# A change to a kernel

A Trainium2 kernel in Tile for eight cores. Each change is traced through the code before it is run; then its result is given, and at the end why.

## The inputs

From the reference program:

~~~python
D_MODEL = 1024
BATCH = 1
SEQ = 1024
DEPTH = 1
CHUNK = 64
QBLK = 128
N_MEM = 256
HEAD_DIM = 64
FOX_HEADS = 8
FOX_W = FOX_HEADS * HEAD_DIM
SWA_HEADS = 8
SWA_KV_HEADS = 2
SWA_Q_W = SWA_HEADS * HEAD_DIM
SWA_KV_W = SWA_KV_HEADS * HEAD_DIM
WINDOW = 128
WINDOW_CHUNKS = WINDOW // CHUNK
MEM_HEADS = 4
MEM_HEAD_DIM = 128
MEM_W = MEM_HEADS * MEM_HEAD_DIM
N_BRANCH = 3
ROPE_THETA = 10000.0
D_FF = ((8 * D_MODEL + 3 * 256 - 1) // (3 * 256)) * 256
EPS = 1e-6
IN_SPLITS = (FOX_W, FOX_W, FOX_W, FOX_HEADS, SWA_Q_W, SWA_KV_W, SWA_KV_W, MEM_W, N_BRANCH * D_MODEL)
D_IN = sum(IN_SPLITS)
kernel_name = 'hybrid_fox_swa_memxattn_gated_block'
_drawn_inputs = setup_float32
def setup_float32(seed: int = 0) -> dict:
    key = jax.random.key(0)
    ks = jax.random.split(key, 20)
    f32 = jnp.float32
    def nrm(k, shape, fan_in):
        return jax.random.normal(k, shape, f32) * (fan_in ** -0.5)
    def gain(k, dim):
        return 1.0 + 0.05 * jax.random.normal(k, (DEPTH, dim), f32)
    return {
        'x': jax.random.normal(ks[0], (BATCH, SEQ, D_MODEL), f32),
        'mem': jax.random.normal(ks[1], (BATCH, N_MEM, D_MODEL), f32),
        'g_mix_pre': gain(ks[2], D_MODEL),
        'g_mix_post': gain(ks[3], D_MODEL),
        'w_in': nrm(ks[4], (DEPTH, D_MODEL, D_IN), D_MODEL),
        'b_fgate': 3.0 + 0.5 * jax.random.normal(ks[5], (DEPTH, FOX_HEADS), f32),
        'b_branch': 0.02 * jax.random.normal(ks[6], (DEPTH, N_BRANCH * D_MODEL), f32),
        'sinks': 0.5 * jax.random.normal(ks[7], (DEPTH, SWA_HEADS), f32),
        'g_mem': gain(ks[8], D_MODEL),
        'w_mem_kv': nrm(ks[9], (DEPTH, D_MODEL, 2 * MEM_W), D_MODEL),
        'w_o_fox': nrm(ks[10], (DEPTH, FOX_W, D_MODEL), FOX_W),
        'w_o_swa': nrm(ks[11], (DEPTH, SWA_Q_W, D_MODEL), SWA_Q_W),
        'w_o_mem': nrm(ks[12], (DEPTH, MEM_W, D_MODEL), MEM_W),
        'w_out': nrm(ks[13], (DEPTH, D_MODEL, D_MODEL), D_MODEL),
        'g_ffn_pre': gain(ks[14], D_MODEL),
        'g_ffn_post': gain(ks[15], D_MODEL),
        'w_ffn_in': nrm(ks[16], (DEPTH, D_MODEL, 2 * D_FF), D_MODEL),
        'w_ffn_out': nrm(ks[17], (DEPTH, D_FF, D_MODEL), D_FF),
    }
def setup_float32(seed=0):
    import zlib
    import numpy as np
    out = dict(_drawn_inputs(seed))
    spreads = {}
    factors = {'b_branch': 8.0, 'sinks': 64.0, 'g_mem': 2.951}
    for name, (base, spread) in spreads.items():
        noise = np.random.default_rng([zlib.crc32(name.encode()), seed]).standard_normal(out[name].shape)
        drawn = base * np.exp(spread * noise) if base else spread * noise
        out[name] = __import__('jax').numpy.asarray(drawn.astype(out[name].dtype))
    for name, factor in factors.items():
        out[name] = (out[name] * factor).astype(out[name].dtype)
    return out
def setup_inputs():
    return {k: jnp.asarray(v).astype(jnp.bfloat16) for k, v in setup_float32(0).items()}
~~~

## The kernel

This version passes the check below.

~~~python
import numpy as np
import ml_dtypes
import concourse.bass as bass
from concourse import mybir
from concourse.kernels.custom_comms.operand import get_peer_info
from concourse.libnrt import PhysicalAddress, logical_to_physical_core_id
bf = mybir.dt.bfloat16
f32 = mybir.dt.float32
A = mybir.ActivationFunctionType
OP = mybir.AluOpType
X = mybir.AxisListType.X
DATA = mybir.DependencyInfo(mybir.DependencyClass.Sync, mybir.DependencyReason.DATA)
G8 = [list(range(8))]
D, S, M, FF = 1024, 1024, 256, 2816
NEG = -1e30
O_FQ, O_FK, O_FV, O_FL, O_SQ, O_SK, O_SV, O_MQ, O_GL = 0, 512, 1024, 1536, 1544, 2056, 2184, 2312, 2824
def input_shard_spec():
    return {"x": (None, ("core_a", "core_b", "hbm"), None)}
def _consts():
    b = np.zeros((128, 512), np.float32)
    b[:, 0:128] = np.eye(128)
    q = np.arange(128)
    b[:, 128:256] = np.where(q[None, :] <= q[:, None], 0.0, NEG)
    b[:, 256:384] = np.where(q[:, None] <= q[None, :], 0.0, NEG)
    for o in (0, 64):
        for i in range(32):
            b[o + 32 + i, 384 + o + i] = -1.0
            b[o + i, 384 + o + 32 + i] = 1.0
    inv = np.float32(10000.0) ** (-np.arange(32, dtype=np.float32) / np.float32(32))
    ang = np.arange(S, dtype=np.float32)[None, :] * inv[:, None].astype(np.float32)
    cs = np.concatenate([np.tile(np.cos(ang), (4, 1)), np.tile(np.sin(ang), (4, 1))], axis=1)
    t = np.zeros((128, 256), np.float32)
    t[:, 0:128] = (q[:, None] <= q[None, :]).astype(np.float32)
    t[:, 128:256] = 1.0
    return b.astype(ml_dtypes.bfloat16), cs.astype(ml_dtypes.bfloat16), t
def kernel(tc, ins, outs):
    nc = tc.nc
    PE, V, ACT, POOL, SP = nc.tensor, nc.vector, nc.scalar, nc.gpsimd, nc.sync
    out = outs[0][0]
    w_in = ins["w_in"][0].rearrange("(k p) c -> p k c", p=128)
    w_mkv = ins["w_mem_kv"][0].rearrange("(k p) c -> p k c", p=128)
    w_out_d = ins["w_out"][0].rearrange("(k p) c -> p k c", p=128)
    w_fi_d = ins["w_ffn_in"][0].rearrange("(k p) c -> p k c", p=128)
    w_fo_d = ins["w_ffn_out"][0].rearrange("(j p) c -> p j c", p=128)
    x_d, mem_d = ins["x"][0], ins["mem"][0]
    cb_np, cs_np, tri_np = _consts()
    cb_d, cs_d, tri_d = nc.inline_tensor(cb_np, "cb"), nc.inline_tensor(cs_np, "cs"), nc.inline_tensor(tri_np, "tri")
    pid = nc.partition_id()
    P = tc.sbuf_pool(name="persist", bufs=1)
    pp = P.__enter__()
    PS = tc.psum_pool(name="psum", bufs=1)
    ps = PS.__enter__()
    BUFS = {"s": 3, "p": 1, "o": 1, "b": 1, "m": 1, "g": 1}
    def bank(tag, name, shape=(128, 512), dt=f32):
        return ps.tile(list(shape), dt, name=name, tag=tag, bufs=BUFS[tag])
    def pt(name, shape, dt=bf):
        return pp.tile(list(shape), dt, name=name, tag=name)
    W = tc.sbuf_pool(name="wo", bufs=1, side="right")
    wp = W.__enter__()
    def wt(name, shape, dt=bf):
        return wp.tile(list(shape), dt, name=name, tag=name)
    recv_a = wt("recv_a", [128, 8, 128])
    recv_m = wt("recv_m", [128, 8, 128])
    recv_g = wt("recv_g", [128, 8, 3, 128])
    cb = pt("cb", [128, 512])
    ident, maskq, perm = cb[:, 0:128], cb[:, 128:256], cb[:, 384:512]
    eps, ones = pt("eps", [128, 1], f32), pt("ones", [128, 128])
    V.memset(eps[:], 1e-6)
    V.memset(ones[:], 1.0 / 1024)
    ACT.preload_act_table_set("natural_log_exp_and_others")
    gvec = pt("gvec", [128, 5, 8])
    gv32 = pt("gv32", [128, 5, 8], f32)
    small, sm32 = pt("small", [128, 2]), pt("sm32", [128, 2], f32)
    x_own = pt("x_own", [128, D])
    xT = pt("xT", [128, 8, 128])
    NP = 4
    wfi = [pt(f"wfi{g}", [128, 8, 2, 256]) for g in range(NP)]
    EP = tc.sbuf_pool(name="early", bufs=1)
    ep = EP.__enter__()
    def et(name, shape, dt=bf):
        return ep.tile(list(shape), dt, name=name, tag=name)
    def k2(name, shape, dt=bf):
        return ep.tile(list(shape), dt, name=name, tag="k2", bufs=14)
    W3 = [128, 8, 128]
    junk = [k2(f"junk{b}", [128, D]) for b in range(2)]
    xs0 = k2("xs0", [128, D])
    wB, wA = k2("wB", W3), k2("wA", W3)
    mb_ = [k2(f"memx{b}", [128, D]) for b in range(2)]
    xs_ = [xs0] + [k2(f"xs{b}", [128, D]) for b in (1, 2)]
    rA, rB = k2("rA", [128, S]), k2("rB", [128, S])
    wMK, wMV, wMQ = k2("wMK", W3), k2("wMV", W3), k2("wMQ", W3)
    cs, wV, tri = et("cs", [128, 2048]), et("wV", [128, 8, 130]), et("tri", [128, 256], f32)
    fq, fk, vf = et("fq", [128, S]), et("fk", [128, S]), et("vf", [128, 8, 65])
    oof, send_f = et("oof", [128, 8, 64]), et("send_f", [64, 8, 128])
    sq, sk, skx = et("sq", [128, S]), et("sk", [128, S]), et("skx", [128, S])
    vs, vsx = et("vs", [128, 8, 65]), et("vsx", [128, 8, 65])
    memT, kmT, vm = et("memT", [128, 8, M]), et("kmT", [128, M]), et("vm", [128, 2, 129])
    mqT, om = et("mqT", [128, 512]), et("om", [128, 4, 128])
    hs = et("hs", [128, 4, 2, 128])
    hT = [et(f"hT{c}", [128, 8, 2, 128]) for c in range(4)]
    wG, bg, bg32 = et("wG", [128, 8, 384]), et("bg", [128, 3]), et("bg32", [128, 3], f32)
    gz = [et(f"gz{i}", [128, S]) for i in range(3)]
    CC = tc.collective(replica_groups=G8, shared_outs=[t[:] for t in hT] + [recv_a[:], recv_m[:], recv_g[:]], sems=10)
    cc = CC.__enter__()
    *s_h, s_fox, s_swa, s_mem, s_g0, s_g1, s_g2 = cc.sems
    s_gate = (s_g0, s_g1, s_g2)
    kvh, mh, qhalf = pid // 4, pid // 2, pid % 2
    def load_g(i, n):
        SP.dma_start(out=gvec[:, i, :], in_=ins[n][0].rearrange("(k p) -> p k", p=128))
        (POOL if i else V).tensor_copy(gv32[:, i, :], gvec[:, i, :])
    SP.dma_start(out=x_own[:], in_=x_d)
    ACT.dma_start(out=cb[:], in_=cb_d[:, :])
    load_g(0, "g_mix_pre")
    for o, c in ((0, O_FQ), (64, O_FK)):
        SP.dma_start(out=wB[:, :, o:o + 64], in_=w_in[:, :, bass.ds(pid * 64 + c, 64)])
    SP.dma_start(out=wA[:, :, 0:64], in_=w_in[:, :, bass.ds(pid * 64 + O_SQ, 64)])
    SP.dma_start(out=wA[:, :, 64:128], in_=w_in[:, :, bass.ds(kvh * 64 + O_SK, 64)])
    POOL.memset(fq[64:67, :], 1.0)
    for t in (vf, vs, vsx):
        POOL.memset(t[:, :, 64:65], 1.0)
    POOL.memset(vm[:, :, 128:129], 1.0)
    lfp, one8 = et("lfp", [128, 8], f32), et("one8", [128, 8], f32)
    POOL.memset(lfp[:], 0.0)
    POOL.memset(one8[:], 1.0)
    def rstd(src, dst, n, name):
        l = pp.tile([128, n], f32, name="lr" + name, tag="lr", bufs=4)
        ACT.activation(l[:], src, A.Ln, bias=eps[:])
        return ACT.activation(dst, l[:], A.Exp, scale=-0.5)
    ms2_, ms, r = et("msx2", [128, 2], f32), et("msx", [128, 1], f32), et("rx", [128, 1], f32)
    ACT.activation(junk[0][:, 0:512], x_own[:, 0:512], A.Square, scale=1.0 / 32, accum_out=ms2_[:, 0:1])
    V.tensor_tensor_reduce(junk[1][:, 512:1024], x_own[:, 512:1024], x_own[:, 512:1024], 1.0 / 1024, 0.0, OP.mult, OP.add, ms2_[:, 1:2])
    V.tensor_tensor(ms[:], ms2_[:, 0:1], ms2_[:, 1:2], op=OP.add)
    rstd(ms[:], r[:], 1, "x")
    for c in range(2):
        V.tensor_scalar(xs_[0][:, 512 * c:512 * c + 512], x_own[:, 512 * c:512 * c + 512], r[:], None, op0=OP.mult)
    i_h = []
    for c in range(4):
        if c % 2 == 0:
            tp = bank("po"[c // 2], "tp", (128, 4, 128), bf)
        for kk in range(2):
            k = 2 * c + kk
            PE.transpose(tp[:, k % 4, :], xs_[0][:, k * 128:(k + 1) * 128], ident)
        for kk in range(2):
            k = 2 * c + kk
            if k % 2 == 0:
                V.tensor_scalar(hs[:, c, kk, :], tp[:, k % 4, :], gv32[:, 0, k:k + 1], None, op0=OP.mult)
            else:
                ACT.activation(hs[:, c, kk, :], tp[:, k % 4, :], A.Copy, scale=gv32[:, 0, k:k + 1])
        i_h.append(cc.remote_dma_broadcast_einops(hT[c][:], hs[:, c], remote_sem=s_h[c], repeat="R p k f -> S p R k f"))
    for c in range(4):
        cc.wait_inc(s_h[c], i_h[c], acquire=[hT[c][:]])
    def hcols(k, h):
        return hT[k // 2][:, 4 * h:4 * h + 4, k % 2, :]
    first = SP.dma_start(out=wV[:, :, 0:64], in_=w_in[:, :, bass.ds(pid * 64 + O_FV, 64)])
    tc.add_manual_dep(first.ins, cc.last_trigger.ins.name, DATA, reason="sends first")
    with tc.issue_after(first.ins):
        SP.dma_start(out=wV[:, :, 64:128], in_=w_in[:, :, bass.ds(kvh * 64 + O_SV, 64)])
        SP.dma_start(out=wV[:, :, 128:129], in_=w_in[:, :, bass.ds(pid + O_FL, 1)])
        SP.dma_start(out=small[:, 0:1], in_=ins["b_fgate"][0, bass.ds(pid, 1)].partition_broadcast(128))
        SP.dma_start(out=small[:, 1:2], in_=ins["sinks"][0, bass.ds(pid, 1)].partition_broadcast(128))
        SP.dma_start(out=bg[:], in_=ins["b_branch"][0, bass.ds(pid * 384, 384)].rearrange("(i p) -> p i", p=128))
        SP.dma_start(out=cs[:], in_=cs_d[:, :])
        SP.dma_start(out=tri[:], in_=tri_d[:, :])
        SP.dma_start(out=wG[:], in_=w_in[:, :, bass.ds(pid * 384 + O_GL, 384)])
        SP.dma_start(out=wMQ[:], in_=w_in[:, :, bass.ds(mh * 128 + O_MQ, 128)])
        for b in range(2):
            SP.dma_start(out=mb_[b][:], in_=mem_d[b * 128:(b + 1) * 128, :])
        load_g(1, "g_mem")
        SP.dma_start(out=wMK[:], in_=w_mkv[:, :, bass.ds(mh * 128, 128)])
        SP.dma_start(out=wMV[:], in_=w_mkv[:, :, bass.ds(mh * 128 + 512, 128)])
        w_fs, w_m, w_o = wt("w_fs", [128, 8, D]), wt("w_m", [128, 4, D]), wt("w_o", [128, 8, D])
        for h in range(2):
            sl = slice(h * 512, h * 512 + 512)
            SP.dma_start(out=w_fs[0:64, :, sl], in_=ins["w_o_fox"][0].rearrange("(r p) c -> p r c", p=64)[:, :, sl])
            SP.dma_start(out=w_fs[64:128, :, sl], in_=ins["w_o_swa"][0].rearrange("(r p) c -> p r c", p=64)[:, :, sl])
            SP.dma_start(out=w_m[:, :, sl], in_=ins["w_o_mem"][0].rearrange("(r p) c -> p r c", p=128)[:, :, sl])
        load_g(2, "g_ffn_pre")
        load_g(3, "g_mix_post")
        load_g(4, "g_ffn_post")
        for k in range(0, 8, 2):
            last_load = SP.dma_start(out=w_o[:, k:k + 2, :], in_=w_out_d[:, k:k + 2, :])
    POOL.tensor_copy(sm32[:], small[:])
    POOL.tensor_scalar(bg32[:], bg[:], -1.0, None, op0=OP.mult)
    pqk = [bank(t, "pqk") for t in "ssgo"]
    for c in range(4):
        for j in range(4):
            w, h = (wB, wB, wA, wA)[j], j % 2
            for k in range(2 * c, 2 * c + 2):
                PE.matmul(pqk[j][:], w[:, k, :], hcols(k, h), start=k == 0, stop=k == 7)
    for h in range(2):
        sl = slice(h * 512, h * 512 + 512)
        ACT.activation(fq[0:64, sl], pqk[h][0:64, :], A.Copy, scale=0.125)
        V.tensor_copy(fk[0:64, sl], pqk[h][64:128, :])
        V.tensor_tensor(rA[:, sl], pqk[2 + h][:], cs[:, sl], op=OP.mult)
        V.tensor_tensor(rB[:, sl], pqk[2 + h][:], cs[:, 1024 + h * 512:1536 + h * 512], op=OP.mult)
    fl = et("fl", [128, 8], f32)
    for g in ((0, 1, 2), (3, 4, 5), (6, 7)):
        n, t0 = len(g), g[0]
        pv = bank("psb"[t0 // 3], "pv", (128, 3, 129))
        for i, t in enumerate(g):
            for k in range(8):
                PE.matmul(pv[:, i, :], hT[k // 2][:, t, k % 2, :], wV[:, k, 0:129], start=k == 0, stop=k == 7)
        V.tensor_scalar(fl[:, t0:t0 + n], pv[:, 0:n, 128], sm32[:, 0:1], None, op0=OP.add)
        V.tensor_copy(vf[:, t0:t0 + n, 0:64], pv[:, 0:n, 0:64])
        ACT.copy(vs[:, t0:t0 + n, 0:64], pv[:, 0:n, 64:128])
    gate_mm = []
    def gate(i):
        for h in range(2):
            sl = slice(h * 512, h * 512 + 512)
            pg = bank("g", "pg")
            for k in range(8):
                mm = PE.matmul(pg[:], wG[:, k, i * 128:(i + 1) * 128], hcols(k, h), start=k == 0, stop=k == 7)
            gate_mm.append(mm.ins)
            ge = ep.tile([128, 512], f32, name="ge", tag="ge", bufs=2)
            ACT.activation(ge[:], pg[:], A.Exp, bias=bg32[:, i:i + 1], scale=-1.0)
            ACT.activation(ge[:], ge[:], A.Ln, bias=1.0)
            ACT.activation(gz[i][:, sl], ge[:], A.Exp, scale=-1.0)
    gate(0)
    pq = bank("m", "pq")
    for k in range(8):
        PE.matmul(pq[:], wMQ[:, k, :], hT[k // 2][:, bass.ds(qhalf * 4, 4), k % 2, :], start=k == 0, stop=k == 7)
    ACT.activation(mqT[:], pq[:], A.Copy, scale=128.0 ** -0.5)
    na, ee, ll, lf = (et(n, [128, 8], f32) for n in ("na", "ee", "ll", "lf"))
    V.scalar_tensor_tensor(na[:], fl[:], -1.0, fl[:], op0=OP.mult, op1=OP.min)
    ACT.activation(ee[:], na[:], A.Exp)
    ll_i = ACT.activation(ll[:], ee[:], A.Ln, bias=1.0)
    lf_i = V.scalar_tensor_tensor(lf[:], fl[:], 0.0, ll[:], op0=OP.min, op1=OP.subtract)
    pc = bank("p", "pc", (128, 8))
    V.tensor_tensor_scan(lfp[:, 1:8], one8[:, 0:7], lf[:, 0:7], 0.0, op0=OP.mult, op1=OP.add)
    PE.matmul(pc[:], tri[:, 0:128], lf[:], start=True, stop=False)
    PE.matmul(pc[:], tri[:, 128:256], lfp[:], start=False, stop=True)
    ncum, r1, r2 = (et(n, [128, 8], f32) for n in ("ncum", "r1", "r2"))
    ext = et("ext", [128, 8, 3])
    V.tensor_scalar(ncum[:], pc[:], -1.0, None, op0=OP.mult)
    V.tensor_copy(ext[:, :, 0], ncum[:])
    V.tensor_tensor(r1[:], ncum[:], ext[:, :, 0], op=OP.subtract)
    V.tensor_copy(ext[:, :, 1], r1[:])
    V.tensor_tensor(r2[:], r1[:], ext[:, :, 1], op=OP.subtract)
    V.tensor_copy(ext[:, :, 2], r2[:])
    px = bank("p", "px", (128, 8, 128), bf)
    for t in range(8):
        PE.transpose(px[0:3, t, :], ext[:, t, :], ident)
    V.tensor_copy(fk[64:67, :], px[0:3, :, :].rearrange("p t c -> p (t c)"))
    nmf, nmf0 = et("nmf", [128, 8], f32), et("nmf0", [128, 8], f32)
    for h in (1, 0):
        for b in (3, 2, 1, 0):
            i = 4 * h + b
            w = (i + 1) * 128
            pf, pT = (ep.tile(sh, bf, name=n, tag=n, bufs=3) for n, sh in (("pf", [128, S]), ("pT", W3)))
            scs = []
            for c in range(0, w, 512):
                c1 = min(w, c + 512)
                last = c1 == w
                sc = bank("s", "sc")
                PE.matmul(sc[:, 0:c1 - c], fq[0:67, i * 128:(i + 1) * 128], fk[0:67, c:c1], start=True, stop=not last)
                if last:
                    PE.matmul(sc[:, i * 128 - c:w - c], ident, maskq, start=False, stop=True)
                V.tensor_reduce(nmf[:, i:i + 1] if last else nmf0[:, i:i + 1], sc[:, 0:c1 - c], axis=X, op=OP.max, negate=True)
                scs.append((sc, c, c1))
            if h == 1:
                V.tensor_tensor(nmf[:, i:i + 1], nmf[:, i:i + 1], nmf0[:, i:i + 1], op=OP.min)
            for sc, c, c1 in scs:
                ACT.activation(pf[:, c:c1], sc[:, 0:c1 - c], A.Exp, bias=nmf[:, i:i + 1])
            pp_ = bank("p", "ptp", (128, 8, 128), bf)
            for j in range(i + 1):
                PE.transpose(pp_[:, j, :], pf[:, j * 128:(j + 1) * 128], ident)
            if i % 2:
                V.tensor_copy(pT[:, 0:i + 1, :], pp_[:, 0:i + 1, :])
            else:
                ACT.copy(pT[:, 0:i + 1, :], pp_[:, 0:i + 1, :])
            po = bank("o", "pof", (128, 65))
            for j in range(i + 1):
                PE.matmul(po[:], pT[:, j, :], vf[:, j, :], start=j == 0, stop=j == i)
            rd = et(f"rdf{i}", [128, 1], f32)
            V.reciprocal(rd[:], po[:, 64:65])
            V.tensor_scalar(oof[:, i, :], po[:, 0:64], rd[:], None, op0=OP.mult)
        pt2 = bank("o", "pt2", (128, 4, 128), bf)
        for b in range(4):
            PE.transpose(pt2[0:64, b, :], oof[:, 4 * h + b, :], ident)
        V.tensor_copy(send_f[:, 4 * h:4 * h + 4, :], pt2[0:64, :, :])
    for h in range(2):
        sl = slice(h * 512, h * 512 + 512)
        for o, dst in ((0, sq), (64, sk)):
            pr = bank("bm"[o // 64], "pr")
            with tc.issue_after(gate_mm[0]):
                PE.matmul(pr[0:64, :], ident[:, o:o + 64], rA[:, sl], start=True, stop=False)
            PE.matmul(pr[0:64, :], perm[:, o:o + 64], rB[:, sl], start=False, stop=True)
            if o == 0:
                ACT.activation(dst[0:64, sl], pr[0:64, :], A.Copy, scale=0.125)
            else:
                ACT.copy(dst[0:64, sl], pr[0:64, :])
    sk4 = sk[0:64, :].rearrange("p (n c) -> p n c", c=128)
    skx4 = skx[0:64, :].rearrange("p (n c) -> p n c", c=128)
    POOL.tensor_copy(skx4[:, :, 0:64], sk4[:, :, 0:64])
    POOL.tensor_copy(skx4[:, 1:8, 64:128], sk4[:, 0:7, 64:128])
    POOL.tensor_copy(skx4[:, 0:1, 64:128], sk4[:, 0:1, 0:64])
    POOL.tensor_copy(vsx[0:64, :, 0:64], vs[0:64, :, 0:64])
    POOL.tensor_copy(vsx[64:128, 1:8, 0:64], vs[64:128, 0:7, 0:64])
    msm, rm_ = et("msm", [128, 2], f32), et("rmm", [128, 2], f32)
    with tc.issue_after(ll_i.ins):
        ACT.activation(junk[1][:], mb_[0][:], A.Square, scale=1.0 / 32, accum_out=msm[:, 0:1])
    with tc.issue_after(lf_i.ins):
        V.tensor_tensor_reduce(junk[0][:], mb_[1][:], mb_[1][:], 1.0 / 1024, 0.0, OP.mult, OP.add, msm[:, 1:2])
    rstd(msm[:], rm_[:], 2, "m")
    for b in range(2):
        V.tensor_scalar(xs_[1 + b][:], mb_[b][:], rm_[:, b:b + 1], None, op0=OP.mult)
    for g in range(2):
        tp = bank("m", "tpm", (128, 4, M), bf)
        for b in range(2):
            for k in range(4):
                PE.transpose(tp[:, k, b * 128:(b + 1) * 128], xs_[1 + b][:, (4 * g + k) * 128:(4 * g + k + 1) * 128], ident)
        for kk in range(4):
            k = 4 * g + kk
            if k % 2 == 0:
                V.tensor_scalar(memT[:, k, :], tp[:, kk, :], gv32[:, 1, k:k + 1], None, op0=OP.mult)
            else:
                ACT.activation(memT[:, k, :], tp[:, kk, :], A.Copy, scale=gv32[:, 1, k:k + 1])
    pk = bank("m", "pk", (128, M))
    for k in range(8):
        PE.matmul(pk[:], wMK[:, k, :], memT[:, k, :], start=k == 0, stop=k == 7)
    V.tensor_copy(kmT[:], pk[:])
    pvm = bank("m", "pvm", (128, 2, 128))
    for b in range(2):
        for k in range(8):
            PE.matmul(pvm[:, b, :], memT[:, k, b * 128:(b + 1) * 128], wMV[:, k, :], start=k == 0, stop=k == 7)
    V.tensor_copy(vm[:, :, 0:128], pvm[:])
    pw, pwT, oos, send_s = (k2(n, W3) for n in ("pw", "pwT", "oos", "send_s"))
    nms0, nms = et("nms0", [128, 8], f32), et("nms", [128, 8], f32)
    nsink = et("nsink", [128, 1], f32)
    POOL.tensor_scalar(nsink[:], sm32[:, 1:2], -1.0, None, op0=OP.mult)
    es = et("es", [128, 8], f32)
    for h in range(2):
        ss = bank("b", "ss", (128, 4, 128))
        hs_ = slice(4 * h, 4 * h + 4)
        for i in range(4):
            n = 4 * h + i
            PE.matmul(ss[0:64, i, :], sq[0:64, n * 128:n * 128 + 64], skx[0:64, n * 128:(n + 1) * 128], start=True, stop=True)
            PE.matmul(ss[64:128, i, :], sq[0:64, n * 128 + 64:(n + 1) * 128], sk[0:64, n * 128:(n + 1) * 128], start=True, stop=True)
        V.tensor_reduce(nms0[:, hs_], ss[:], axis=X, op=OP.max, negate=True)
        V.tensor_scalar(nms[:, hs_], nms0[:, hs_], nsink[:], None, op0=OP.min)
        for i in range(4):
            n = 4 * h + i
            ACT.activation(pw[:, n, :], ss[:, i, :], A.Exp, bias=nms[:, n:n + 1])
        ACT.activation(es[:, hs_], nms[:, hs_], A.Exp, bias=sm32[:, 1:2])
        ptw = bank("b", "ptw", (128, 4, 128), bf)
        for i in range(4):
            PE.transpose(ptw[:, i, :], pw[:, 4 * h + i, :], ident)
        V.tensor_copy(pwT[:, hs_, :], ptw[:])
        po = bank("b", "pos", (128, 4, 65))
        for i in range(4):
            n = 4 * h + i
            if n == 0:
                PE.matmul(po[0:64, i, :], pwT[0:64, 0, 0:64], vsx[0:64, 0, :], start=True, stop=True)
            else:
                PE.matmul(po[0:64, i, :], pwT[:, n, 0:64], vsx[:, n, :], start=True, stop=True)
            PE.matmul(po[64:128, i, :], pwT[:, n, 64:128], vs[:, n, :], start=True, stop=True)
        dn, rd = et(f"dns{h}", [128, 4, 1], f32), et(f"rds{h}", [128, 4, 1], f32)
        V.tensor_tensor(dn[:], po[:, :, 64:65], es[:, hs_].unsqueeze(2), op=OP.add)
        V.reciprocal(rd[:], dn[:])
        V.tensor_tensor(oos[:, hs_, 64:128], po[:, :, 0:64], rd[:].to_broadcast([128, 4, 64]), op=OP.mult)
        pt2 = bank("b", "pt2s", (128, 4, 128), bf)
        for b in range(4):
            PE.transpose(pt2[64:128, b, :], oos[:, 4 * h + b, 64:128], ident)
        V.tensor_copy(send_s[64:128, hs_, :], pt2[64:128, :, :])
    pmq, pm, send_m = k2("pmq", [128, 4, M]), k2("pm", [128, 2, 4, 128]), k2("send_m", W3)
    POOL.memset(send_m[:], 0.0)
    nmm = et("nmm", [128, 4], f32)
    for g in range(2):
        sm = bank("s", "sm", (128, 2, M))
        for i in range(2):
            b = 2 * g + i
            PE.matmul(sm[:, i, :], mqT[:, b * 128:(b + 1) * 128], kmT[:], start=True, stop=True)
        V.tensor_reduce(nmm[:, 2 * g:2 * g + 2], sm[:], axis=X, op=OP.max, negate=True)
        for i in range(2):
            b = 2 * g + i
            ACT.activation(pmq[:, b, :], sm[:, i, :], A.Exp, bias=nmm[:, b:b + 1])
        ptm = bank("p", "ptm", (128, 2, 2, 128), bf)
        for i in range(2):
            for j in range(2):
                PE.transpose(ptm[:, j, i, :], pmq[:, 2 * g + i, j * 128:(j + 1) * 128], ident)
        V.tensor_copy(pm[:, :, 2 * g:2 * g + 2, :], ptm[:])
        po = bank("o", "pom", (128, 2, 129))
        for i in range(2):
            for j in range(2):
                PE.matmul(po[:, i, :], pm[:, j, 2 * g + i, :], vm[:, j, :], start=j == 0, stop=j == 1)
        rd = et(f"rdm{g}", [128, 2, 1], f32)
        V.reciprocal(rd[:], po[:, :, 128:129])
        V.tensor_tensor(om[:, 2 * g:2 * g + 2, :], po[:, :, 0:128], rd[:].to_broadcast([128, 2, 128]), op=OP.mult)
    pt_ = bank("m", "pt_", (128, 4, 128), bf)
    for b in range(4):
        PE.transpose(pt_[:, b, :], om[:, b, :], ident)
    V.tensor_copy(send_m[:, bass.ds(qhalf * 4, 4), :], pt_[:])
    i_fox = cc.remote_dma_broadcast_einops(recv_a[0:64], send_f[:], remote_sem=s_fox, rearrange="R p S f -> S p R f")
    i_swa = cc.remote_dma_broadcast_einops(recv_a[64:128], send_s[64:128], remote_sem=s_swa, rearrange="R p S f -> S p R f")
    i_mem = cc.remote_dma_broadcast_einops(recv_m[:], send_m[:], remote_sem=s_mem, rearrange="R p S f -> S p R f")
    i_gate = []
    for i in range(3):
        if i:
            gate(i)
        i_gate.append(cc.remote_dma_broadcast_einops(recv_g[:, :, i, :], gz[i][:], remote_sem=s_gate[i], rearrange="R p (S f) -> S p R f"))
    tp = bank("g", "tpx", (128, 8, 128), bf)
    for k in range(8):
        PE.transpose(tp[:, k, :], x_own[:, k * 128:(k + 1) * 128], ident)
    ACT.copy(xT[:], tp[:])
    EP.__exit__(None, None, None)
    FP = tc.sbuf_pool(name="late", bufs=1, reuse_waits="tile")
    fp = FP.__enter__()
    def lt(name, shape, dt=bf):
        return fp.tile(list(shape), dt, name=name, tag=name)
    recent = []
    def paced(out, in_):
        with tc.issue_after((recent or [last_load])[-1].ins):
            d = SP.dma_start(out=out, in_=in_)
        if len(recent) >= 3:
            tc.add_manual_dep(d.ins, recent[-3].ins.name, DATA, reason="pacing")
        recent.append(d)
    for g in range(11):
        t = wfi[g] if g < NP else lt(f"wfi{g}", [128, 8, 2, 256])
        for kh in range(2):
            for ac in range(2):
                paced(t[:, 4 * kh:4 * kh + 4, ac, :], w_fi_d[:, 4 * kh:4 * kh + 4, ac * FF + g * 256:ac * FF + g * 256 + 256])
        if g >= NP:
            wfi.append(t)
    wfo = []
    def load_wfo(pool, g):
        t = pool.tile([128, 2, D], bf, name=f"wfo{g}", tag=f"wfo{g}")
        for j in range(2):
            paced(t[:, j, :], w_fo_d[:, 2 * g + j, :])
        wfo.append(t)
    tmp_tiles = dict(tm=8, lr=2, rr=2)
    def tm(name, shape=(128, 8, 64), dt=bf):
        tag = {64: "rr" if dt == bf else "lr", 8: "tm"}[shape[1]]
        return fp.tile(list(shape), dt, name=name, tag=tag, bufs=tmp_tiles[tag])
    x1b_ = [lt(f"x1b{h}", [128, 8, 64]) for h in range(2)]
    x1 = [lt(f"x1f{h}", [128, 8, 64], f32) for h in range(2)]
    h2T = [lt(f"h2T{h}", [128, 8, 64]) for h in range(2)]
    for g in range(8):
        load_wfo(fp, g)
    cc.wait_inc(s_mem, i_mem, acquire=[recv_m[:]])
    cc.wait_inc(s_fox, i_fox, acquire=[recv_a[0:64]])
    cc.wait_inc(s_swa, i_swa, acquire=[recv_a[64:128]])
    for i in range(3):
        cc.wait_inc(s_gate[i], i_gate[i], acquire=[recv_g[:, :, i, :]])
    HC = [slice(0, 64), slice(64, 128)]
    rm = wt("rm", [128, 4, 1, 128])
    V.tensor_copy(rm[:], recv_m[:].rearrange("p (h two) f -> p h two f", two=2)[:, :, bass.ds(pid // 4, 1), :])
    eg = recv_g[:].rearrange("p r i f -> p (r i) f")
    mT = [wt(f"mT{h}", [128, 8, 64]) for h in range(2)]
    for h in range(2):
        ys = [bank(("sss", "bmg")[h][i], f"y{i}", (128, 8, 64)) for i in range(3)]
        for d in range(8):
            c = slice(d * 128, (d + 1) * 128)
            for i in range(4):
                PE.matmul(ys[2][:, d, :], w_m[:, i, c], rm[:, i, 0, HC[h]], start=i == 0, stop=i == 3)
        for g in range(2):
            for d in range(4 * g, 4 * g + 4):
                c = slice(d * 128, (d + 1) * 128)
                for r in range(8):
                    PE.matmul(ys[0][:, d, :], w_fs[0:64, r, c], recv_a[0:64, r, HC[h]], start=r == 0, stop=r == 7)
                    PE.matmul(ys[1][:, d, :], w_fs[64:128, r, c], recv_a[64:128, r, HC[h]], start=r == 0, stop=r == 7)
            ds_ = slice(4 * g, 4 * g + 4)
            ts = []
            for i in (2, 0, 1):
                t = wp.tile([128, 4, 64], bf, name="mt", tag="mt", bufs=8)
                V.tensor_tensor(t[:], ys[i][:, ds_, :], eg[:, 8 * i + 4 * g:8 * i + 4 * g + 4, HC[h]], op=OP.mult)
                ts.append(t)
            t = wp.tile([128, 4, 64], bf, name="mt", tag="mt", bufs=8)
            V.tensor_tensor(t[:], ts[0][:], ts[1][:], op=OP.add)
            V.tensor_tensor(mT[h][:, ds_, :], t[:], ts[2][:], op=OP.add)
    def bc(ap, n):
        return ap.unsqueeze(2).to_broadcast([128, n, 64]) if ap.shape[-1] == n else ap.unsqueeze(1).to_broadcast([128, n, 64])
    def stats(sq, tag, name):
        st = bank(tag, "st", (128, 64))
        for d in range(8):
            PE.matmul(st[:], ones[:], sq[:, d, :], start=d == 0, stop=d == 7)
        l, r = tm("l" + name, (128, 64), f32), tm("r" + name, (128, 64))
        ACT.activation(l[:], st[:], A.Ln, bias=eps[:])
        ACT.activation(r[:], l[:], A.Exp, scale=-0.5)
        return r
    def scaled(acc, gi, tag, name):
        sq, u, t = (tm(n + name) for n in ("sq", "u", "t"))
        for g in range(2):
            ds_ = slice(4 * g, 4 * g + 4)
            ACT.activation(sq[:, ds_, :], acc[g][:], A.Square)
            V.tensor_tensor(u[:, ds_, :], acc[g][:], bc(gv32[:, gi, ds_], 4), op=OP.mult)
        r = stats(sq, tag, name)
        V.tensor_tensor(t[:], u[:], bc(r[:], 8), op=OP.mult)
        return t
    for h in range(2):
        mix = [bank(t, "mix", (128, 4, 64)) for t in ("po", "bm")[h]]
        for d in range(8):
            for k in range(8):
                PE.matmul(mix[d // 4][:, d % 4, :], w_o[:, k, d * 128:(d + 1) * 128], mT[h][:, k, :], start=k == 0, stop=k == 7)
        t = scaled(mix, 3, "gp"[h], f"a{h}")
        x1b, x1f = x1b_[h], x1[h]
        V.tensor_tensor(x1b[:], t[:], xT[:, :, HC[h]], op=OP.add)
        POOL.tensor_tensor(x1f[:], t[:], xT[:, :, HC[h]], op=OP.add)
        sq, u, h2 = tm(f"sqb{h}"), tm(f"ub{h}"), h2T[h]
        ACT.activation(sq[:], x1b[:], A.Square)
        V.tensor_tensor(u[:], x1b[:], bc(gv32[:, 2, :], 8), op=OP.mult)
        r = stats(sq, "gp"[h], f"b{h}")
        V.tensor_tensor(h2[:], u[:], bc(r[:], 8), op=OP.mult)
    W.__exit__(None, None, None)
    CC.__exit__(None, None, None)
    RP = tc.sbuf_pool(name="rest", bufs=1, side="right", reuse_waits="tile")
    rp = RP.__enter__()
    def rt(name, shape, dt=bf):
        return rp.tile(list(shape), dt, name=name, tag=name)
    fin = rt("fin", [128, 8, 1024])
    POOL.memset(fin[:], 0.0)
    CC = tc.collective(replica_groups=G8, shared_outs=[fin[:]], sems=4)
    cc = CC.__enter__()
    s_fin = cc.sems
    for g in range(8, 11):
        load_wfo(rp, g)
    uT = [rt(f"uT{h}", [128, 22, 64]) for h in range(2)]
    for h in range(2):
        for j0 in range(0, 22, 4):
            n = min(4, 22 - j0)
            pu = bank("s", "pu", (128, 2, 4, 64))
            for jj in range(n):
                j = j0 + jj
                for ac in range(2):
                    for k in range(8):
                        PE.matmul(pu[:, ac, jj, :], wfi[j // 2][:, k, ac, (j % 2) * 128:(j % 2 + 1) * 128], h2T[h][:, k, :], start=k == 0, stop=k == 7)
            e = rp.tile([128, 4, 64], f32, name="e", tag="e", bufs=3)
            ACT.activation(e[:, 0:n, :], pu[:, 0, 0:n, :], A.Exp, scale=-1.0)
            p = rp.tile([128, 4, 64], f32, name="p", tag="p", bufs=3)
            ACT.activation(e[:, 0:n, :], e[:, 0:n, :], A.Ln, bias=1.0)
            ACT.activation(e[:, 0:n, :], e[:, 0:n, :], A.Exp, scale=-1.0)
            V.tensor_tensor(p[:, 0:n, :], pu[:, 0, 0:n, :], e[:, 0:n, :], op=OP.mult)
            V.tensor_tensor(uT[h][:, j0:j0 + n, :], p[:, 0:n, :], pu[:, 1, 0:n, :], op=OP.mult)
    def core(rank, arm):
        return PhysicalAddress.from_phys(logical_to_physical_core_id(arm.logical - arm.logical % 8 + rank, arm.node_id_4), node_id=arm.node_id_4)
    def ffn_out(h):
        yo = [bank(t, "yo", (128, 4, 64)) for t in ("po", "bm")[h]]
        for d in range(8):
            for j in range(22):
                PE.matmul(yo[d // 4][:, d % 4, :], wfo[j // 2][:, j % 2, d * 128:(d + 1) * 128], uT[h][:, j, :], start=j == 0, stop=j == 21)
        return yo
    def finish(h, yo):
        t = scaled(yo, 4, "g", f"c{h}")
        x2 = rt(f"x2{h}", [128, 8, 64])
        for g in range(2):
            po = bank("s", "pob", (128, 4, 128), bf)
            ds_ = slice(4 * g, 4 * g + 4)
            V.tensor_tensor(x2[:, ds_, :], t[:, ds_, :], x1[h][:, ds_, :], op=OP.add)
            for d in range(4 * g, 4 * g + 4):
                PE.transpose(po[HC[h], d % 4, :], x2[:, d, :], ident)
            o, i_ = ob[HC[h], 512 * g:512 * g + 512], po[HC[h]].rearrange("p d c -> p (d c)")
            if g == 0:
                ACT.copy(o, i_)
            else:
                V.tensor_copy(o, i_)
    ob = rt("ob", [128, D])
    finish(0, ffn_out(0))
    yo1 = ffn_out(1)
    for h in range(2):
        if h:
            finish(1, yo1)
        for arm in tc.SwitchCoreId([mybir.EngineType.Pool]):
            rank = arm.logical % 8
            peer = get_peer_info(arm.pa, core(0, arm))
            for g in range(2):
                sl = slice(g * 512, g * 512 + 512)
                cc.remote_dma(fin[HC[h], rank, sl], ob[HC[h], sl], remote_sem=s_fin[2 * h + g], pid=peer.peer_pid, routing_id=peer.peer_routing_id, dma_engine_mask=peer.peer_dma_mask)
            if rank == 0:
                got = sum(bin(get_peer_info(core(r, arm), arm.pa).peer_dma_mask).count("1") for r in range(8))
                for g in range(2):
                    cc.wait_inc(s_fin[2 * h + g], got, acquire=[fin[HC[h], :, g * 512:g * 512 + 512]])
        for g in range(2):
            sl = slice(g * 512, g * 512 + 512)
            SP.dma_start(out=out[:, sl].rearrange("(r p) f -> p r f", p=128)[HC[h]], in_=fin[HC[h], :, sl])
    CC.__exit__(None, None, None)
    RP.__exit__(None, None, None)
    FP.__exit__(None, None, None)
    PS.__exit__(None, None, None)
    P.__exit__(None, None, None)
~~~

## The check

Each version is built for the chip and then run in the instruction-level simulator with its race detector on. The run must end, and the outputs must be finite and agree with the reference within bounds. A version can fail by a data race, a semaphore race, a deadlock, NaN or inf, wrong values, a read of memory that it has not written, or a refusal by the build. The simulator fills memory that was never written with NaN and refuses most reads of bytes that still belong to an earlier tile. Tile gives a tile its slot at its first write; tiles of one tag take their slots in the order in which the code first writes them, while other ready work may be reordered; a deadlock over slots is found when the kernel is built.

## Change 1, to the kernel above

~~~diff
--- before.py
+++ after.py
@@ -121,6 +121,8 @@
     POOL.memset(vm[:, :, 128:129], 1.0)
     lfp, one8 = et("lfp", [128, 8], f32), et("one8", [128, 8], f32)
     POOL.memset(lfp[:], 0.0)
+    one512 = et("one512", [128, 512], f32)
+    POOL.memset(one512[:], 1.0)
     POOL.memset(one8[:], 1.0)
     def rstd(src, dst, n, name):
         l = pp.tile([128, n], f32, name="lr" + name, tag="lr", bufs=4)
@@ -213,8 +215,8 @@
             gate_mm.append(mm.ins)
             ge = ep.tile([128, 512], f32, name="ge", tag="ge", bufs=2)
             ACT.activation(ge[:], pg[:], A.Exp, bias=bg32[:, i:i + 1], scale=-1.0)
-            ACT.activation(ge[:], ge[:], A.Ln, bias=1.0)
-            ACT.activation(gz[i][:, sl], ge[:], A.Exp, scale=-1.0)
+            POOL.tensor_scalar(ge[:], ge[:], 1.0, None, op0=OP.add)
+            POOL.tensor_tensor(gz[i][:, sl], one512[:], ge[:], op=OP.divide)
     gate(0)
     pq = bank("m", "pq")
     for k in range(8):
@@ -448,19 +450,20 @@
     mT = [wt(f"mT{h}", [128, 8, 64]) for h in range(2)]
     for h in range(2):
         ys = [bank(("sss", "bmg")[h][i], f"y{i}", (128, 8, 64)) for i in range(3)]
-        for d in range(8):
-            c = slice(d * 128, (d + 1) * 128)
-            for i in range(4):
-                PE.matmul(ys[2][:, d, :], w_m[:, i, c], rm[:, i, 0, HC[h]], start=i == 0, stop=i == 3)
         for g in range(2):
             for d in range(4 * g, 4 * g + 4):
                 c = slice(d * 128, (d + 1) * 128)
                 for r in range(8):
                     PE.matmul(ys[0][:, d, :], w_fs[0:64, r, c], recv_a[0:64, r, HC[h]], start=r == 0, stop=r == 7)
                     PE.matmul(ys[1][:, d, :], w_fs[64:128, r, c], recv_a[64:128, r, HC[h]], start=r == 0, stop=r == 7)
+        for d in range(8):
+            c = slice(d * 128, (d + 1) * 128)
+            for i in range(4):
+                PE.matmul(ys[2][:, d, :], w_m[:, i, c], rm[:, i, 0, HC[h]], start=i == 0, stop=i == 3)
+        for g in range(2):
             ds_ = slice(4 * g, 4 * g + 4)
             ts = []
-            for i in (2, 0, 1):
+            for i in range(3):
                 t = wp.tile([128, 4, 64], bf, name="mt", tag="mt", bufs=8)
                 V.tensor_tensor(t[:], ys[i][:, ds_, :], eg[:, 8 * i + 4 * g:8 * i + 4 * g + 4, HC[h]], op=OP.mult)
                 ts.append(t)
~~~

### Trace

1. Hunks in diff order.
 - Hunk 1: new early-pool tile `one512`, [128, 512] f32, 2048 B per partition, own tag, one slot, memset to 1.0 on POOL.
 - Hunk 2: in `gate(i)`, the ACT Ln and final Exp become a POOL add in place on `ge` and a POOL divide into `gz[i][:, sl]`.
 - Hunk 3: the `ys[2]` matmuls move behind the `ys[0]`/`ys[1]` matmuls; the multiply loop gets its own `g` loop and order 0, 1, 2. Banks: tag s for h=0; b, m, g for h=1. Tag `mt`, 8 slots.

2. Does 2048 B more fit? Bytes per partition, small tiles padded to 32:
 - Persist: 32768 for four `wfi`, 4096 for `x_own` and `xT`, 1024 `cb`, 256 `ones`, about 480 small: 38624.
 - Right pool: receives 10240, weights 40960, `rm` 1024, `mT` 2048, `mt` 4096: 58368.
 - Early before: `k2` 28672, `hT` 16384, `pf` and `pT` 12288, `wG` and `gz` 12288, `sq`/`sk`/`skx` 6144, `cs`, `memT`, `ge`, and `fq` with `fk` 4096 each (16384), the rest about 15776: near 107936.
 - With `one512`: 109984. The sum is 206976, against about 208 KiB usable as the Trainium skill's SBUF page gives it. About 6 KB stay free. The late pool opens after `EP.__exit__`, so it does not add.

3. Who writes `one512` before its read? `POOL.memset(one512[:], 1.0)` covers all 512 columns, and the divide reads `one512[:]` whole. The first read is in `gate(0)`, later in code. Nothing rewrites it, and its slot is not shared. Initialised.

4. `gate(0)`, h=0: PE fills bank g with k=0..7; `ge` = exp(-(z+b)) from ACT, with `bg32` already negated. POOL makes 1+exp, then 1/(1+exp) into columns 0:512 of `gz[0]`. The removed pair computed exp(-ln(1+e)), the same sigmoid. h=1 fills 512:1024. `gate(2)` does likewise for `gz[2]`. The divisor is above 1, so no division by zero; logits of unit-like scale with bias spread 0.16 keep exp far from overflow. Operand order: in0 is `one512`, in1 is `ge`, so it is not inverted.

5. Are the POOL operands legal? `ge`, `one512` and `gz` are SBUF tiles; PSUM `pg` is still read only by ACT. Shapes are 128x512 on all three, f32 in and bf16 out. The skill does not list divide per engine for `tensor_tensor`; the printed lines give no refusal, yet this remains the least supported operand.

6. Could two successive POOL instructions see stale bytes? The GPSIMD page warns that the cores are not mutually ordered, but here each core reads only partitions it wrote itself in both instructions. Tile also tracks the dependency on `ge`. The broadcast of `gz[i][:]` reads bytes written by POOL rather than ACT; it is a tracked tile read after a tile write, so the send waits on the divide.

7. Slots of `ge`: two. `gate(1)` h=0 takes the slot of `gate(0)` h=0, freed by its divide. That divide needs ACT, PE, the arrived `hT`, the loads of `wG` and `bg`, and V's reads of the `pqk` tile that held bank g before. Can POOL sit behind something needing it? `send_m`'s memset needs an old `k2` slot, whose users (`junk`, `memx`, weights and others) do not depend on a gate's divide. The fox, swa and mem sends need no `gz`. No cycle appears. `gate_mm` is filled as before, so `issue_after(gate_mm[0])` holds.

8. Hunk 3, h=0: y0, y1, y2 take three s banks, now first written in order 0, 1, 2. d=0 runs r=0..7 alternately into y0 and y1, which are different banks, so the two row tiles never share one. Each start clears its own bank's bits only when the previous d group there is complete. Then y2 receives d=0..7, each with i=0..3. At d=7 all 8x64 columns of all three banks are written. The multiplies follow in code and read written columns only.

9. h=1 uses b, m, g. The stats tile on g for `a0` comes after `ys[2]` in first-write order; it waits for the h=1 multiplies, which depend on PE and `eg`, not on the stats. `mt`: per g three products plus one sum; the fifth onward through the 16 reuse slots released by the adds. g=0 takes 4 and g=1 takes 4, filling the 8 before h=1 begins; all have readers already available. Indices: `eg` rows 8i+4g to +4, at most 16+4+4=24, inside 24.

10. The sum is now (y0+y1)+y2 in bf16 instead of (y2+y0)+y1: only rounding of one intermediate moves. Receive waits for all sources stand before both loops, so reordering reads nothing early.

11. Nothing followed to a failure. The riskiest new access is the POOL divide into `gz[i]` feeding the remote send; the tracked read in `cc.remote_dma_broadcast_einops(recv_g[:, :, i, :], gz[i][:], ...)` orders it. A refusal of divide on POOL is the residual doubt. Forecast: it passes.

Verdict before the run: it passes the check (chance of passing: 83 in 100).

### Result

The version was refused by the build.

~~~text
AssertionError: tensor_tensor on nc.gpsimd: divide with in0 dt.float32, in1 dt.float32 and out dt.bfloat16 has no Pool-engine datapath: with a floating-point out the Pool engine runs only pow, or add, subtract and mult on floating-point inputs (neuron-cc: NCC_IBIR766 "the Pool engine only supports pow/add/subtract/mult for float TensorTensor", or NCC_IXCG966 / NCC_IXCG083 when in0 is a 32- or 64-bit integer); use nc.vector.tensor_tensor
~~~

## Trying a fix

Steps 5 and 11 only left this as a doubt; the build confirms it. The message names `tensor_tensor` on nc.gpsimd with divide, in0 and in1 float32 and out bfloat16, and says that with a floating-point out the Pool engine runs only pow, add, subtract and mult. Those dtypes are `one512`, `ge` and `gz[i]` in `POOL.tensor_tensor(gz[i][:, sl], one512[:], ge[:], op=OP.divide)`, the line that the change put in place of the ACT Exp. The preceding `POOL.tensor_scalar` is an add and is not what was refused. No other printed line divides on POOL. One repair is to form 1/(1+e) on another engine, and still off ACT. The message points to nc.vector.tensor_tensor; all three operands can stay as they are, and the add can stay on POOL.

~~~diff
--- before.py
+++ after.py
@@ -217,5 +217,5 @@
             ACT.activation(ge[:], pg[:], A.Exp, bias=bg32[:, i:i + 1], scale=-1.0)
             POOL.tensor_scalar(ge[:], ge[:], 1.0, None, op0=OP.add)
-            POOL.tensor_tensor(gz[i][:, sl], one512[:], ge[:], op=OP.divide)
+            V.tensor_tensor(gz[i][:, sl], one512[:], ge[:], op=OP.divide)
     gate(0)
     pq = bank("m", "pq")
~~~

The refused instruction no longer goes to POOL, and the replacement is the one the message names. It reads two full float32 SBUF tiles that both start at partition 0, and Tile orders it after the POOL add on `ge` and before the send of `gz[i]`. No bytes are added. The new risk is a wait of V on POOL, with no cycle visible; the reordered `ys` block stays untested until the build gets past this line, but its banks and written columns hold. Chance of passing: 88 in 100.

The patched version stopped with an error in the simulator.

~~~text
concourse.bass_interp.WorkerFailure: Worker process crashed during simulation: 1 (exit code 1), 2 (exit code 1), 3 (exit code 1), 4 (exit code 1), 5 (exit code 1), 6 (exit code 1), 7 (exit code 1), 8 (exit code 1)
Worker 1 raised NotImplementedError: DVE TensorTensor wait:S[Pool_88]>=15 out=[dt.bfloat16@gz0_172_set:[[1024, 128], [1, 512]]] in=[dt.float32@one512_194_set:[[512, 128], [1, 512]], dt.float32@ge_401_set:[[512, 128], [1, 512]]] op=AluOpType.divide  layer=timed_kernel: divide has no VectorE implementation on trn2 (neuron-cc rejects it); use GpSimd
(The other workers' errors are in this exception's `raised`, and on stderr.)
~~~

### A second try, on top of the first

The run shows that the first try's cause was right but its patch fell short: the build's refusal is gone, and the divide now fails on the engine it was moved to. The message comes from worker 1; the others crashed too, their texts left out. It names DVE TensorTensor with op divide, out `gz0`, in `one512` and `ge`, and says divide has no VectorE implementation on trn2. Its advice, GpSimd, meets the first refusal, since `gz[i]` is bfloat16. So the change's divide `tensor_tensor` fits neither engine here. The repair has to form 1/(1+e) by an instruction that exists: `V.reciprocal`, already used on float32 tiles such as `rd`, in place on `ge`. A POOL copy then writes `gz[i]`. Nothing reads `one512` any more, so it goes.

~~~diff
--- before.py
+++ after.py
@@ -122,6 +122,4 @@
     lfp, one8 = et("lfp", [128, 8], f32), et("one8", [128, 8], f32)
     POOL.memset(lfp[:], 0.0)
-    one512 = et("one512", [128, 512], f32)
-    POOL.memset(one512[:], 1.0)
     POOL.memset(one8[:], 1.0)
     def rstd(src, dst, n, name):
@@ -217,5 +215,6 @@
             ACT.activation(ge[:], pg[:], A.Exp, bias=bg32[:, i:i + 1], scale=-1.0)
             POOL.tensor_scalar(ge[:], ge[:], 1.0, None, op0=OP.add)
-            V.tensor_tensor(gz[i][:, sl], one512[:], ge[:], op=OP.divide)
+            V.reciprocal(ge[:], ge[:])
+            POOL.tensor_copy(gz[i][:, sl], ge[:])
     gate(0)
     pq = bank("m", "pq")
~~~

No divide is left. The reciprocal keeps float32 on both sides, as at `rd`, and the copy only rounds to bfloat16, so the gate is the same sigmoid. Tile orders add, reciprocal, copy and send through `ge` and `gz[i]`, and 2048 bytes per partition are freed. The new risk is the POOL to V to POOL hop between engines, where no cycle appears. The reordered `ys` block now runs for the first time; its order and banks look sound. Chance of passing: 90 in 100.

The patched version passed the check.

The pass confirms that the gates come out right through `V.reciprocal` and a POOL copy, and the reordered `ys` block passes with them; it was not tested alone, and the patched version was not run on a chip. The patch cures both faults. It gives up the divide on POOL, with one instruction more per half and a POOL to V to POOL hop.

## Why change 1 failed

Two rules decide the case, and both come from the messages. With a floating-point out the Pool engine has no divide in a `tensor_tensor`, and on trn2 that op has no VectorE implementation either. Before the change the gate used no divide at all: ACT formed the quotient as a Ln followed by an Exp with `scale=-1.0`.

On a chip. The build refuses this version, so no program exists and nothing reaches a chip.

The trace in hindsight. Step 5 visited the right line and left it open. It wrote that "the printed lines give no refusal", and step 11 kept divide on POOL as "the residual doubt", yet forecast a pass. What was assumed is that SBUF placement, matching shapes and floating-point dtypes make an elementwise op legal on any engine. The first try kept that assumption for V and relied on the advice at the end of the first message; the second run refuted it.

The printed code offered a warning: its one other Pool `tensor_tensor` is the `OP.add` that writes `x1f`, and no divide appears anywhere else. The attention denominators all go through `V.reciprocal` and a multiply. That only raises the odds; the rules themselves are stated in the messages.

Step 9 is also loose. It says "the fifth onward through the 16 reuse slots". There are 8 slots and 16 `mt` tiles over both halves, so the ninth is the first that has to reuse one. It also says "g=0 takes 4 and g=1 takes 4", which fits 8 slots and contradicts the "fifth". The conclusion there is unaffected, and the reordered block stands in the patched version, which passed.

To carry over. When elementwise work moves to another engine, check the op itself against what that engine runs for the given input and output dtypes: by these messages, a Pool `tensor_tensor` with a floating-point out is limited to pow, or add, subtract and mult on floating-point inputs, and VectorE on trn2 has no divide there. Check the engine that a message recommends in the same way.
